# A change to a kernel

A Trainium2 kernel in raw Bass. Each change is traced through the code before it is run; then its result is given, and at the end why.

## The inputs

From the reference program:

~~~python
D_MODEL = 1024
BATCH = 1
SEQ = 512
DEPTH = 1
GDN_HEADS = 8
GDN_HEAD_DIM = 128
GDN_WIDTH = GDN_HEADS * GDN_HEAD_DIM
SSD_HEADS = 16
SSD_HEAD_DIM = 64
SSD_WIDTH = SSD_HEADS * SSD_HEAD_DIM
SSD_GROUPS = 2
SSD_STATE = 128
BC_WIDTH = SSD_GROUPS * SSD_STATE
MIX_WIDTH = GDN_WIDTH + SSD_WIDTH
CONV_K = 7
CHUNK = 64
N_EXPERTS = 16
EXPERT_FF = 512
EC_FACTOR = 2
EPS = 1e-6
DT_MIN = 1e-3
DT_MAX = 0.1
CONV_CH = 3 * GDN_WIDTH + SSD_WIDTH + 2 * BC_WIDTH
GATE_CH = GDN_WIDTH + SSD_WIDTH
SCALAR_CH = 4 * GDN_HEADS + 2 * SSD_HEADS
PROJ_OUT = CONV_CH + GATE_CH + SCALAR_CH
F32 = jnp.float32
DEPTH_2 = 2
HEAD_DIM = 64
MLA_HEADS = 6
MLA_NOPE = 64
MLA_ROPE = 32
MLA_V = 64
MLA_Q_LORA = 256
MLA_KV_LORA = 128
NSA_HEADS = 6
NSA_KV_HEADS = 2
NSA_GROUP = NSA_HEADS // NSA_KV_HEADS
NSA_BRANCHES = 3
CMP_LEN = 32
CMP_STRIDE = 16
CMP_HIDDEN = 128
SEL_LEN = 64
SEL_TOPK = 16
WINDOW = 512
SB_HEADS = 4
D_MIX = MLA_HEADS * MLA_V + NSA_HEADS * HEAD_DIM + SB_HEADS * HEAD_DIM
def setup_inputs(seed=0):
    out = dict(first_inputs(seed))
    for name, value in second_inputs(seed + 1).items():
        if name != "x":
            out[name + "_2"] = value
    return out
def setup_inputs(seed=0):
    import zlib
    import numpy as np
    out = dict(_drawn_inputs(seed))
    spreads = {}
    factors = {'conv_b': 3.464,
     'gdn_norm_w': 4.628,
     'ssd_D': 6.873,
     'ssd_norm_w': 3.528,
     'norm2_w': 3.378,
     'ffn1_norm_2': 4.707,
     'mix_norm_2': 4.656,
     'mla_q_norm_2': 8.0,
     'mla_kv_norm_2': 8.0,
     'nsa_gate_bias_2': 5.224,
     'nsa_cmp_pos_k_2': 8.0,
     'ffn2_norm_2': 5.405,
     'final_norm_2': 8.184,
     'nsa_cmp_pos_v_2': 4.308}
    for name, (base, spread) in spreads.items():
        noise = np.random.default_rng([zlib.crc32(name.encode()), seed]).standard_normal(out[name].shape)
        drawn = base * np.exp(spread * noise) if base else spread * noise
        out[name] = __import__('jax').numpy.asarray(drawn.astype(out[name].dtype))
    for name, factor in factors.items():
        out[name] = (out[name] * factor).astype(out[name].dtype)
    return out
~~~

## The kernel

This version passes the check below. Parts that the changes do not touch are left out, as marked.

~~~python
from contextlib import ExitStack, contextmanager
import concourse.bass as bass
import numpy as np
from concourse import mybir
F32 = mybir.dt.float32
F32R = mybir.dt.float32r
BF16 = mybir.dt.bfloat16
U8 = mybir.dt.uint8
ALU = mybir.AluOpType
ACT = mybir.ActivationFunctionType
AX = mybir.AxisListType.X
P = 128
T = 512
D = 1024
KD = D // P
NT = T // P
SLAB = 2048
SLOTS = 4
EPS = 1e-6
GH = 8
SH = 16
SG = 2
GK = 7
NG = GH + SH
NE = 16
# ... lines 26 to 28 left out
FT = FF // P
# ... lines 30 to 47 left out
        self.eng, self.sem, self.n = eng, sem, 0
# ... lines 49 to 52 left out
def cut(buf, at, *shape):
    n = int(np.prod(shape))
    flat = buf[:, at:at + n]
    if len(shape) == 1:
        return flat
    names = "abcd"[:len(shape)]
    return flat.rearrange(f"p ({' '.join(names)}) -> p {' '.join(names)}", **dict(zip(names, shape)))
# ... lines 60 to 65 left out
        ins = pe.matmul(out, weights(k), moving(k), start=(k == 0), stop=(k == n - 1))
    return ins
def columns(m, i, half, width=P):
    w = m.ring[:, i % SLOTS, :].rearrange("p (k n) -> p k n", k=KD)
    return lambda k: w[:, k, half * P:half * P + width]
def norm_stage(nc, m, name, src, gain, dst, tiles=KD, width=D):
    with stage(nc, m, name) as (block, sem):
        squared, summed, rooted, mean, chain = sem(5)
        sq = cut(m.norm_tmp, 0, 2, T)
# ... lines 75 to 112 left out
def resid_norm_stage(nc, m, name, gain, dst, renew=False):
# ... lines 114 to 116 left out
        gained, summed, mean, rooted, inverted, renewed, squared, folded = sem(8)
        rstd = cut(m.norm_tmp, 0, T)
        sq = cut(m.norm_tmp, 0, 2, T)
# ... lines 120 to 153 left out
def ffn_stage(nc, m, name, gain, slabs, scale):
    with ExitStack() as ctx:
# ... lines 156 to 161 left out
        gates, lift, rstd = sb("gates", 2, T, dt=F32), sb("lift", T, dt=F32)[:, :], m.squares
# ... lines 163 to 165 left out
        with stage(nc, m, name) as (block, sem):
# ... lines 167 to 269 left out
            def _(pe):
                def parts(out, w, q, x, start, stop):
                    pairs = ((w_hi, x[0]), (w_hi, x[1]), (w_lo, x[0]))
# ... lines 273 to 319 left out
def down_stage(nc, m, name, slabs, first, src, tiles, scale):
    n_slabs = tiles // 2
    with ExitStack() as ctx:
# ... lines 323 to 326 left out
        with stage(nc, m, name) as (block, sem):
            landed = sem(SLOTS)
            hi_done, split, used, banked, renewed, squared, folded = sem(7)
            sq = cut(m.norm_tmp, 0, 2, T)
# ... lines 331 to 378 left out
def constants():
# ... lines 380 to 387 left out
    def rope(rot, starts, width):
        half = rot // 2
        turn = np.zeros((P, P), np.float32)
# ... lines 391 to 409 left out
    lane = np.arange(P)
    side, direction = lane // 16 % 2, lane % 16 // 8
    c["lane"] = np.stack([(side == s) & (direction == d) for d in range(2) for s in range(2)], 1)
    levels = []
    for b in (1, 2, 4, 8, 16, 32, 64):
        low = (k // (2 * b) == j // (2 * b)) & (k % (2 * b) >= b) & (j % (2 * b) < b)
# ... lines 416 to 418 left out
def scalars_stage(nc, m, io):
# ... lines 420 to 424 left out
    flat = {n: s[n].rearrange("p t d h -> p t (d h)") for n in ("g", "step", "from_start", "to_end", "total")}
    soft = raw[:, :, 16:64]
    with stage(nc, m, "scalars") as (block, sem):
        loaded, projected, act_in, act_out, chain, summed = sem(6)
        @block.sync
        def _(sp):
            sp.dma_start(w, io["w_scal"]).then_inc(loaded, 16)
            sp.dma_start(bias, io["scal_bias"].partition_broadcast(P)).then_inc(loaded, 16)
            sp.dma_start(a_log, io["scal_a_log"].partition_broadcast(P)).then_inc(loaded, 16)
        @block.tensor
        def _(pe):
            pe.wait_ge(loaded, 48)
            for t in range(NT):
                ins = product(pe, m.ps[:, t, 0:64], lambda k: m.xT[:, k, tok(t)], lambda k: w[:, k, :])
            ins.then_inc(projected, 1)
# ... lines 440 to 446 left out
            ins.then_inc(summed, 1)
        @block.scalar
        def _(act):
            act.wait_ge(loaded, 48)
# ... lines 451 to 457 left out
            act.activation(flat["from_start"], cum, ACT.Exp).then_inc(act_out, 1)
            act.activation(flat["total"], m.ps[:, 5, 0:192].rearrange("p (t h) -> p t h", t=NT), ACT.Exp)
            act.activation(flat["to_end"], tmp, ACT.Exp).then_inc(act_out, 1)
        @block.vector
        def _(dve):
            link = Chain(dve, chain)
            dve.wait_ge(projected, 1)
# ... lines 465 to 474 left out
            dve.wait_ge(summed, 1)
# ... lines 476 to 479 left out
            dve.tensor_tensor(s["beta_decay"], s["beta"], s["from_start"][:, :, :, 0:GH], ALU.mult)
            dve.tensor_tensor(s["step_to_end"], s["step"][:, :, :, GH:], s["to_end"][:, :, :, GH:], ALU.mult)
TAPS = [GK // 2] + [j for j in range(GK) if j != GK // 2]
def convolve(dve, m, srcs, dsts, cols, projected, counts, steps, done):
    n = len(srcs)
    for i, tap in enumerate(TAPS):
        shift = tap - GK // 2
        for s, d, col, count in zip(srcs, dsts, cols, counts):
            if i == 0:
                dve.wait_ge(projected, count)
                ins = dve.tensor_scalar(d, s, col[:, tap:tap + 1], col[:, GK:GK + 1], ALU.mult, ALU.add)
            else:
                dve.wait_ge(steps, done + 1 - n)
# ... lines 493 to 495 left out
            ins.then_inc(steps, 1)
            done += 1
    return done
def mixer_tiles(nc, m, name, slabs, group, columns_in, n_conv, n_gate, c, gate, copies):
    tiles = n_conv + n_gate
    with stage(nc, m, name) as (block, sem):
        landed = sem(SLOTS)
        projected, steps, cols_in, gate_read, silued = sem(5)
        @block.sync
        def _(sp):
            sp.dma_start(m.cols, columns_in).then_inc(cols_in, 16)
            for i in range(tiles // 2):
                if i >= SLOTS:
                    sp.wait_ge(projected, 2 * (i - SLOTS + 1))
# ... lines 510 to 516 left out
        def _(pe):
            for n in range(tiles):
                if n % 2 == 0:
                    slab_landed(pe, landed, n // 2)
                if n >= 8:
                    pe.wait_ge(steps, 14)
                product(pe, m.ps[:, n % 8, :], columns(m, n // 2, n % 2), lambda k: m.xT[:, k, :])\
                    .then_inc(projected, 1)
        @block.vector
        def _(dve):
            dve.wait_ge(cols_in, 16)
            done = 0
            for a in range(0, n_conv, 2):
                two = (a, a + 1)
                done = convolve(dve, m, [m.ps[:, n, :] for n in two], [c[:, n, :] for n in two],
                                [m.cols[:, 8 * n:8 * n + 8] for n in two], projected,
                                [n + 1 for n in two], steps, done)
        @block.scalar
        def _(act):
            for n in range(n_conv):
                act.wait_ge(steps, 14 * (n // 2 + 1))
                act.activation(c[:, n, :], c[:, n, :], ACT.Silu)
            for n in range(n_gate):
                act.wait_ge(projected, n_conv + n + 1)
                act.activation(gate[:, n, :], m.ps[:, (n_conv + n) % 8, :], ACT.Silu)
def gdn_heads(nc, m, io):
    w = m.work
    c = cut(w, 0, 6, T)
    at = [8 * T]
    def four(n=4):
        piece = cut(w, at[0], n, NT, P)
        at[0] += n * T
        return piece
# ... lines 550 to 560 stand in the diff
    chains = [(d, hh) for d in range(2) for hh in range(2)]
    upto, after = (m.upto_f, m.upto_b), (m.after_f, m.after_b)
    pairs, low = GH // 2, 16
    levels = (4, 5, 6)
    stacked = lambda a: a.rearrange("p c t i -> p (c t) i").rearrange("p m (r s i) -> p r i s m", s=2, i=low)
    lanes = [cut(spare, 6 * T + n * T, low, 2 * low) for n in range(2)]
    diag, inv = cut(m.norm_tmp, 0, low, low), cut(m.norm_tmp, 256, low, low)
    outer = m.norm_tmp[:, 512:768]
    ub, ob, sb = (4, 7), (5, 0), (6, 1)
    flat = lambda a: a.rearrange("p t i -> p (t i)")
    wide = lambda col: col.unsqueeze(2).to_broadcast([P, NT, P])
    scal = lambda name, p, d, hh: m.scal[name][:, :, d, 2 * p + hh]
    by_chunk = lambda bank: m.ps[:, bank, :].rearrange("p (t i) -> p t i", t=NT)
# ... lines 574 to 580 stand in the diff
        added, o_squared, o_summed, o_shifted, o_rooted, o_scaled, out_done, chain = sem(8)
        @block.sync
        def _(sp):
            for p in range(pairs):
                if p:
                    sp.wait_ge(steps, 42 * p)
                sp.dma_start(m.cols, io["gdn_cols"][p]).then_inc(cols_in, 16)
                for s in range(4 * p, 4 * p + 4):
                    if s >= 2:
                        sp.wait_ge(projected, 2 * s - 2)
                    sp.dma_start(slab(s).rearrange("p k n -> p (k n)"), io["w_gdn"][s]).then_inc(landed[s % 2], 16)
# ... lines 592 to 606 stand in the diff
                    pool.memset(piece, 0.0).then_inc(cleared, 1)
        @block.tensor
        def _(pe):
            def tile(p, n):
                s = 4 * p + n // 2
                pe.wait_ge(landed[s % 2], 16 * (s // 2 + 1))
                if n >= 4:
                    pe.wait_ge(steps, 42 * p + 14 * (n // 2 - 1))
                elif p:
                    pe.wait_ge(nt_done, 4 * p)
                product(pe, m.ps[:, n % 4, :], lambda k: slab(s)[:, k, n % 2 * P:n % 2 * P + P],
                        lambda k: m.xT[:, k, :]).then_inc(projected, 1)
# ... lines 619 to 640 stand in the diff
                        for t in range(NT):
                            ins = pe.matmul(m.ps[:, i, tok(t)], nT[:, i, t, :], x[:, i, t, :], start=True,
                                            stop=True)
# ... lines 644 to 654 left out
            def recurrence(q):
# ... lines 656 to 661 left out
                for s in range(NT):
# ... lines 663 to 677 left out
                    if s < NT - 1:
# ... lines 679 to 682 left out
                        for i, (d, hh) in enumerate(chains):
                            ins = pe.matmul(m.ps[:, sb[e], tok(i)], k_out[:, i, chunk(s, d), :], u[:, e, i, :],
# ... lines 685 to 688 left out
                    for i, (d, hh) in enumerate(chains):
# ... lines 690 to 693 left out
                        ins = pe.matmul(m.ps[:, ob[e], tok(i)], u[:, e, i, :], dec[:, i, t, :], start=(s == 0),
                                        stop=True)
                    ins.then_inc(o_done, 1)
            def tokens(p):
                if p:
                    pe.wait_ge(o_read, 2 * NT * p)
# ... lines 700 to 706 stand in the diff
                        .then_inc(decays, 1)
                    pe.matmul(m.ps[:, 2 * i + 1, :], after[d], flat(gu[:, i, :, :]), start=True, stop=True)\
                        .then_inc(decays, 1)
                for i in range(4):
                    pe.wait_ge(laid_b, 4 * p + i + 1)
# ... lines 712 to 718 stand in the diff
                        ins = pe.transpose(m.ps[:, 4 + n, tok(t)], c[:, 2 + n, tok(t)], m.ident)
                    ins.then_inc(turned, 1)
                for i, (d, hh) in enumerate(chains):
# ... lines 722 to 727 left out
                for i, (d, hh) in enumerate(chains):
# ... lines 729 to 732 left out
            for p in range(pairs + 1):
                if p < pairs:
                    for n in range(8):
# ... lines 736 to 743 stand in the diff
                    inverse(p - 1)
                    recurrence(p - 1)
                if p < pairs:
                    tokens(p)
            pe.wait_ge(o_read, 2 * NT * pairs)
            out(pairs - 1)
        @block.scalar
        def _(act):
            def out_roots(q):
                for hh in range(2):
                    act.wait_ge(o_shifted, 2 * q + hh + 1)
                    act.activation(back[hh], back[hh], ACT.Sqrt).then_inc(o_rooted, 1)
            def out_squares(q):
                for hh in range(2):
                    act.wait_ge(added, 2 * q + hh + 1)
                    act.activation(back[hh], both[hh], ACT.Square).then_inc(o_squared, 1)
            def project(p):
# ... lines 761 to 780 stand in the diff
                        act.wait_ge(first, 12 * q + 4 * (l - 4) + i + 1)
                        act.activation(flat(xp[:, i, :, :]), m.ps[:, i, :], ACT.Copy).then_inc(copied, 1)
            def recurrence(q):
                for i in range(4):
                    act.wait_ge(w_done, 4 * q + i + 1)
                    act.activation(flat(minus_w[:, i, :, :]), m.ps[:, i, :], ACT.Copy, scale=-1.0)\
                        .then_inc(w_read, 1)
                if q:
                    act.wait_ge(out_done, 2 * q)
# ... lines 790 to 801 left out
            def tokens(p):
                for i in range(4):
                    for half, dst in ((0, q_dec), (1, dec)):
                        act.wait_ge(decays, 8 * p + 2 * i + half + 1)
# ... lines 806 to 815 stand in the diff
                if p < pairs:
                    tokens(p)
                if p:
                    out_squares(p - 1)
            out_roots(pairs - 1)
        @block.vector
        def _(dve):
            link = Chain(dve, chain)
# ... lines 824 to 839 stand in the diff
                if a == 0:
                    dve.wait_ge(cols_in, 16 * p + 16)
                    if p:
                        dve.wait_ge(qd_done, 4 * p)
                        dve.wait_ge(kb_done, 4 * p)
# ... lines 845 to 865 stand in the diff
                    rows = slice(32 * r, 32 * r + 32)
                    last = dve.transpose(got[rows], stacked(nT)[rows, r])
                link(last)
                link(dve.tensor_scalar(diag, half(got, 0), side(0, 0), None, ALU.mult))
                for d, s in ((0, 1), (1, 0), (1, 1)):
                    part = half(got, s) if d == 0 else turn(half(got, s))
                    link(dve.scalar_tensor_tensor(diag, part, side(d, s), diag, ALU.mult, ALU.add))
                link(dve.memset(inv, 0.0))
                link(dve.memset(inv.rearrange("p i j -> p (i j)")[:, 0:low * low:low + 1], 1.0))
                for j in range(low - 1):
                    n = low - 1 - j
                    rest = cut(outer, 0, n, j + 1)
# ... lines 878 to 883 stand in the diff
                        link(dve.tensor_scalar(half(lanes[n], s), own, side(0, s), None, ALU.mult))
                        link(dve.scalar_tensor_tensor(half(lanes[n], s), other, side(1, s), half(lanes[n], s),
                                                      ALU.mult, ALU.add))
                    for r in range(4):
                        rows = slice(32 * r, 32 * r + 32)
                        dve.transpose(stacked(dst)[rows, r], lanes[n][rows]).then_inc(updated, 1)
            def inverse(q):
                for l in levels:
                    for i, (d, hh) in enumerate(chains):
                        up, low_ = (m.upper, m.lower) if d == 0 else (m.lower, m.upper)
                        level = lambda mask: mask[:, l, :].unsqueeze(1).to_broadcast([P, NT, P])
                        dve.wait_ge(filled, 12 * q + 4 * (l - 4) + i + 1)
# ... lines 896 to 903 stand in the diff
                    dve.wait_ge(s_done, 3 * q + s + 1)
                    if s >= 2:
                        dve.wait_ge(o_done, NT * q + s)
                    for i, (d, hh) in enumerate(chains):
                        if s == 0:
                            ins = dve.tensor_copy(state[:, e, i, :], m.ps[:, sb[e], tok(i)])
                        else:
                            dve.wait_ge(s_read, 12 * q + 4 * (s - 1) + i + 1)
                            ins = dve.scalar_tensor_tensor(state[:, e, i, :], state[:, 1 - e, i, :],
                                                           m.scal["total"][:, chunk(s, d), d,
# ... lines 914 to 921 stand in the diff
            def tokens(p):
                for i, (d, hh) in enumerate(chains):
                    dve.wait_ge(rowed, 4 * p + i + 1)
                    dve.tensor_tensor(flat(kb[:, i, :, :]), c[:, 2 + hh, :], m.ps[:, i, :], ALU.mult)\
# ... lines 926 to 943 stand in the diff
                    dve.scalar_tensor_tensor(flat(nT[:, i, :, :]), m.ps[:, i, :], -1.0,
                                             flat(dec[:, i, :, :]), ALU.mult, ALU.mult).then_inc(nt_done, 1)
                for i, (d, hh) in enumerate(chains):
                    q = flat(q_dec[:, i, :, :])
                    dve.tensor_tensor(q, q, c[:, hh, :], ALU.mult).then_inc(qd_done, 1)
                for i in range(4):
                    dve.wait_ge(scored, 8 * p + 4 + i + 1)
                    dve.tensor_tensor(flat(dec[:, i, :, :]), flat(dec[:, i, :, :]), m.ps[:, 4 + i, :], ALU.mult)\
# ... lines 952 to 971 stand in the diff
                if p < pairs:
                    tokens(p)
            out_shift(pairs - 1)
            out_scale(pairs - 1)
def ssd_group(nc, m, io, g):
    w = m.work
    c, gate = cut(w, 0, 6, T), cut(w, 6 * T, 4, T)
    at = [10 * T]
    def piece(*shape):
        p = cut(w, at[0], *shape)
        at[0] += int(np.prod(shape))
# ... lines 983 to 989 left out
    gu = cut(m.norm_tmp, 0, 2, NT, P)
    cur = m.cur_ssd
    upto, after = (m.upto_f, m.upto_b), (m.after_f, m.after_b)
    heads = bass.ds(8 * g, 8)
# ... lines 994 to 999 left out
        turned, crossed = sem(2)
# ... lines 1001 to 1027 left out
    with stage(nc, m, "ssd_states") as (block, sem):
        fresh, chain = sem(2)
# ... lines 1030 to 1052 left out
    with stage(nc, m, "ssd_heads") as (block, sem):
        laid, decays, decayed, scored, y_done, chain, y_read = sem(7)
# ... lines 1055 to 1064 left out
        def _(pe):
            for j in range(5):
                for n in range(4 * j, 4 * j + 4) if j < 4 else ():
                    d = n % 2
                    flat = gu[:, n % 2, :, :].rearrange("p t i -> p (t i)")
# ... lines 1070 to 1072 left out
                    pe.matmul(m.ps[:, 2 * (n % 2), :], m.ones, flat, start=True, stop=True).then_inc(decays, 1)
# ... lines 1074 to 1125 left out
    with stage(nc, m, "ssd_norm") as (block, sem):
        squared, summed, mean, rooted, chain = sem(5)
        sq = cut(m.ring_flat, 0, 4, T)
        rstd = cut(m.norm_tmp, 0, T)
        @block.scalar
        def _(act):
            for i in range(4):
                act.activation(sq[:, i, :], y[:, i, :], ACT.Square).then_inc(squared, 1)
            act.wait_ge(mean, 1)
            act.activation(rstd, rstd, ACT.Sqrt).then_inc(rooted, 1)
        @block.tensor
        def _(pe):
            for i in range(4):
                pe.wait_ge(squared, i + 1)
                ins = pe.matmul(m.ps[:, 0, :], m.ones, sq[:, i, :], start=(i == 0), stop=(i == 3))
            ins.then_inc(summed, 1)
        @block.vector
        def _(dve):
            link = Chain(dve, chain)
            dve.wait_ge(summed, 1)
            dve.tensor_scalar(rstd, m.ps[:, 0, :], 1.0 / (4 * P), EPS, ALU.mult, ALU.add).then_inc(mean, 1)
            dve.wait_ge(rooted, 1)
            link(dve.reciprocal(rstd, rstd))
            for i in range(4):
                dve.scalar_tensor_tensor(m.mixed[:, 8 + 4 * g + i, :], y[:, i, :], m.cols[:, 52 + i:53 + i],
                                         rstd, ALU.mult, ALU.mult)
def experts(nc, m, io):
# ... lines 1153 to 1158 left out
    peak, total = cut(w, small + 256, NT), cut(w, small + 260, NT)
    top = cut(w, small + 264, 8)[0:NE]
    rest, chosen, ones_row, count = (cut(w, small + 288 + T * i, T)[0:NE] for i in range(4))
# ... lines 1162 to 1171 stand in the diff
            for t in range(NT):
                ins = product(pe, m.ps[:, 0, t * NE:(t + 1) * NE], lambda k: m.xT[:, k, tok(t)],
                              lambda k: router[:, k, :])
            ins.then_inc(logits, 1)
            pe.wait_ge(normed, 1)
# ... lines 1177 to 1179 left out
            pe.wait_ge(placed, 1)
            for t in range(NT):
                ins = pe.transpose(m.ps[:, 2, t * NE:(t + 1) * NE], chosen[:, tok(t)], m.ident[0:NE, 0:NE])
            ins.then_inc(back, 1)
        @block.scalar
        def _(act):
            act.wait_ge(shifted, 1)
            act.activation(affinity, affinity, ACT.Exp).then_inc(exped, 1)
        @block.vector
        def _(dve):
            link = Chain(dve, chain)
            link(dve.memset(ones_row, 1.0))
            dve.wait_ge(logits, 1)
            ps = m.ps[:, 0, 0:NT * NE].rearrange("p (t e) -> p t e", t=NT)
            link(dve.tensor_reduce(peak, ps, AX, ALU.max))
            dve.tensor_tensor(affinity, ps, by_expert(peak), ALU.subtract).then_inc(shifted, 1)
            dve.wait_ge(exped, 1)
            link(dve.tensor_reduce(total, affinity, AX, ALU.add))
            link(dve.reciprocal(total, total))
            dve.tensor_tensor(affinity, affinity, by_expert(total), ALU.mult).then_inc(normed, 1)
# ... lines 1200 to 1207 left out
            dve.tensor_scalar(chosen, count, -1.0, None, ALU.add).then_inc(placed, 1)
            dve.wait_ge(back, 1)
            dve.tensor_copy(slot_of, m.ps[:, 2, 0:NT * NE].rearrange("p (t e) -> p t e", t=NT))
    with stage(nc, m, "pick") as (block, sem):
        turned, copied, picked, weighted, gathered, put_done, freed, put_read = sem(8)
# ... lines 1213 to 1278 left out
    spare = m.xT[:, :, :].rearrange("p k t -> p (k t)")
# ... lines 1280 to 1282 left out
    pairs = NE // 2
    with stage(nc, m, "experts") as (block, sem):
        landed = sem(slots)
        used, silued, hidden, turned, turned_read, y_read = sem(6)
# ... lines 1287 to 1296 left out
        def _(pe):
# ... lines 1298 to 1300 left out
            def gate_or_up(i, part):
                for s in range(2):
                    at = 2 * (gate_done(i) - 2) + 4 * part + 2 * s
                    both = [slab(at + e).rearrange("p (k n) -> p k n", k=4) for e in range(2)]
# ... lines 1305 to 1310 left out
            def turn(i):
# ... lines 1312 to 1317 left out
            def down(i):
# ... lines 1319 to 1321 left out
                for s in range(2):
                    at = 2 * (down_done(i) - 2) + 2 * s
                    both = [slab(at + e).rearrange("p (r n) -> p r n", r=2) for e in range(2)]
# ... lines 1325 to 1369 left out
    with stage(nc, m, "scatter") as (block, sem):
        done, renewed, squared, folded = sem(4)
        sq = cut(m.norm_tmp, 0, 2, T)
# ... lines 1373 to 1389 left out
HD = 64
# ... lines 1391 to 1394 left out
GATES = 3 * NSA_H
# ... lines 1396 to 1406 left out
        b.projected = sb("projected", TILES2 * T)
        b.f = cut(b.projected, 0, TILES2, T)
        b.v = sb("values", NT, T)[:, :, :]
        b.gates = sb("gates", NT, GATES)[:, :, :]
# ... lines 1411 to 1433 left out
def project2(nc, m, b, slabs):
    n_slabs = 10
    x = m.ring[:, 2:4, :].rearrange("p s n -> p (s n)").rearrange("p (k t) -> p k t", k=KD)
    with ExitStack() as ctx:
# ... lines 1438 to 1441 left out
        with stage(nc, m, "mix_project") as (block, sem):
            landed = sem(2)
            x_hi_done, x_done, hi_done, split, projected, read_v, read_a = sem(7)
# ... lines 1445 to 1527 left out
def rope_stage(nc, m, name, tiles, tmp, after=None):
    with stage(nc, m, name) as (block, sem):
        turned, read, scaled, chain, done, swapped = sem(6)
# ... lines 1531 to 1563 left out
        landed, projected, read_v, read_a = sem(4)
# ... lines 1565 to 1608 left out
        blocks_in, hidden_done, cleared, cubed, tanhed, ready, small_done, chain = sem(8)
# ... lines 1610 to 1673 left out
def attention(nc, m, b, dst):
    units = attention_units()
    n_units, half = len(units), NSA_H // 2
# ... lines 1677 to 1695 left out
    with stage(nc, m, "attention") as (block, sem):
        scored, maxed, exped, scaled, turned, copied, summed, read = sem(8)
        cmp_scored, cmp_masked, cmp_shifted, cmp_exped, cmp_ready, chain = sem(6)
# ... lines 1699 to 1826 left out
        def _(dve):
            steps = 0
# ... lines 1829 to 1870 left out
            def compressed_scale(part):
# ... lines 1872 to 1879 left out
                gate = b.gates.rearrange("p t (j s n) -> p s j t n", s=2, n=3)[:, part, :, :, 0]
                at = marked(dve.tensor_tensor(total.rearrange("p (h t) -> p h t", t=NT),
# ... lines 1882 to 1888 left out
            gates = b.gates.rearrange("p t (h n) -> p t h n", n=3)[:, :, :, 0]
# ... lines 1890 to 1905 left out
def stick_breaking(nc, m, b, pair, dst):
    scale = HD ** -0.5
# ... lines 1908 to 1914 left out
    beta = lambda e, t: piece(1, e, t)
    rem = lambda e, t: piece(2, e, t)
    bank = lambda e, t: m.ps[:, NT * e + t, span(t)]
    with stage(nc, m, f"sticks_{pair}") as (block, sem):
        scored, absed, logged, rem_done, suffixed, added, exped, masked, summed, chain, scaled, mins = sem(12)
        @block.tensor
        def _(pe):
# ... lines 1922 to 1933 left out
            for e in range(2):
                h = 2 * pair + e
                pe.wait_ge(masked, NT * (e + 1))
# ... lines 1937 to 1940 left out
            ins.then_inc(summed, 1)
        @block.scalar
        def _(act):
            for n, (e, t) in enumerate(units):
                act.wait_ge(scored, n + 1)
                act.activation(rem(e, t), bank(e, t), ACT.Copy, scale=scale).then_inc(scaled, 1)
# ... lines 1947 to 1949 left out
            for n, (e, t) in enumerate(units):
                act.wait_ge(absed, n + 1)
                act.activation(soft(e, t), soft(e, t), ACT.Exp, scale=-1.0).then_inc(absed, 1)
# ... lines 1953 to 1955 left out
            for n, (e, t) in enumerate(units):
                act.wait_ge(added, n + 1)
                act.activation(beta(e, t), beta(e, t), ACT.Exp).then_inc(exped, 1)
        @block.vector
        def _(dve):
            link = Chain(dve, chain)
            for n, (e, t) in enumerate(units):
                dve.wait_ge(scaled, n + 1)
                dve.tensor_scalar(beta(e, t), rem(e, t), 0.0, None, ALU.min).then_inc(mins, 1)
# ... lines 1965 to 1971 left out
            for n, (e, t) in enumerate(units):
                dve.wait_ge(suffixed, n + 1)
                dve.tensor_tensor(beta(e, t), beta(e, t), bank(e, t), ALU.add).then_inc(added, 1)
            for n, (e, t) in enumerate(units):
                dve.wait_ge(exped, n + 1)
                own = b.sb[e][1][:, t, tok(t)]
                dve.tensor_tensor(own, own, strict, ALU.mult).then_inc(masked, 1)
            dve.wait_ge(summed, 1)
            dve.tensor_copy(dst[:, (MLA_H + NSA_H) // 2 + pair, :], m.ps[:, 0, :])
def mixer2(nc, m, io, l):
    slabs = io["w_mix2"][l]
    with mixer2_memory(nc, m) as b:
# ... lines 1984 to 1986 left out
        with nc.sbuf_tensor("mix2_turned", [P, KD, T], F32) as turned:
# ... lines 1988 to 2005 left out
def layer(nc, m, io, l):
    with stage(nc, m, "layer_in") as (block, sem):
        loaded = sem()
        @block.sync
        def _(sp):
            sp.dma_start(m.layer_cols, io["layer_cols"][l]).then_inc(loaded, 16)
            sp.dma_start(m.gate_bias, io["gate_bias"][l].partition_broadcast(P)).then_inc(loaded, 16)
            sp.wait_ge(loaded, 32)
    ffn_stage(nc, m, "ffn1", m.col["ffn1"], io["w_ffn1"][l], 0.5)
    mixer2(nc, m, io, l)
    ffn_stage(nc, m, "ffn2", m.col["ffn2"], io["w_ffn2"][l], 0.5)
def memory(nc, ctx):
    m = Buffers()
    def sb(name, *shape, dt=F32):
        return ctx.enter_context(nc.sbuf_tensor(name + "_sb", [P, *shape], dt))
    m.signals = [ctx.enter_context(nc.semaphore(f"signal_{i}")) for i in range(48)]
    m.ps = ctx.enter_context(nc.psum_tensor("psum", [P, 8, T], F32))
    m.resid = sb("resid", KD, T)
    m.squares = sb("squares", T)[:, :]
    floats, _ = constants()
    m.const = sb("const", sum(v.shape[1] for v in floats.values()))
    at = 0
    view = {}
    for n, v in floats.items():
        view[n] = m.const[:, at:at + v.shape[1]]
# ... lines 2031 to 2036 stand in the diff
    m.half_buf = sb("const_bf", 2, P, dt=BF16)
    m.ident_bf, m.causal_bf = m.half_buf[:, 0, :], m.half_buf[:, 1, :]
    m.gain_buf = sb("gains", GAIN_WIDTH)
    m.gains, at = {}, 0
# ... lines 2041 to 2045 left out
    m.col, at = {}, 0
# ... lines 2047 to 2055 left out
        m.xT = sb("normed", KD, T)
        m.ring_flat = sb("ring", SLOTS * SLAB)
        m.ring = m.ring_flat[:, :].rearrange("p (s n) -> p s n", s=SLOTS)
        m.mixed = sb("mixed", 2 * KD, T)
# ... lines 2060 to 2092 left out
def layout_first(a):
# ... lines 2094 to 2096 left out
    gate, z = 4608 + np.arange(D), 4608 + D + np.arange(D)
    s = 6656
    scal = np.concatenate([s + np.arange(16), s + 16 + np.arange(8), s + 32 + np.arange(16),
# ... lines 2100 to 2139 left out
def ffn_slabs(gate, up, down):
    k = D // P
    both = np.stack([gate.reshape(k, P, FT, P), up.reshape(k, P, FT, P)], 3)
    return np.concatenate([both.transpose(2, 1, 0, 3, 4).reshape(FT, P, SLAB), row_slabs(down)])
def layout_second(a):
    mix, cols = [], []
    z = lambda *s: np.zeros(s, np.float32)
    for l in range(LAYERS):
# ... lines 2148 to 2151 left out
        gate = np.concatenate([part["gate"], z(D, P - GATES)], 1)
# ... lines 2153 to 2176 left out
def layout_consts():
    floats, bytes_ = constants()
    return {"const_f": np.concatenate(list(floats.values()), 1), "level_masks": bytes_}
def start_stage(nc, m, io):
    x = cut(m.work, 0, NT, D)
    mask_in = cut(m.work, NT * D, m.masks.shape[1])
    with stage(nc, m, "start") as (block, sem):
        x_in, const_in, turned, renewed, squared, folded = sem(6)
        sq = cut(m.norm_tmp, 0, 2, T)
# ... lines 2186 to 2218 left out
        turned, copied_v, copied_a, stored = sem(4)
# ... lines 2220 to 2267 left out
def kernel(**inputs):
# ... lines 2269 to 2272 left out
    io = {n: nc.dram_tensor(n, v.shape, mybir.dt.from_np(v.dtype), kind="ExternalInput").ap()
          for n, v in arrays.items()}
    io["out"] = nc.dram_tensor("out", (T, D), F32, kind="ExternalOutput").ap()
# ... lines 2276 to 2278 left out
~~~

## The check

Each version is built for the chip and then run in the instruction-level simulator with its race detector on. The run must end, and the outputs must be finite and agree with the reference within bounds. A version can fail by a data race, a semaphore race, a deadlock, NaN or inf, wrong values, a read of memory that it has not written, or a refusal by the build. The simulator fills memory that was never written with NaN and refuses most reads of bytes that still belong to an earlier tile.

## Change 1, to the kernel above

~~~diff
--- before.py
+++ after.py
@@ -550,11 +550,14 @@
     k_in, k_out, v_in = four(), four(), four()
     q_dec, dec, nT, x, xt = four(), four(), four(), four(), four()
     kb = xp = cut(m.ring_flat, 0, 4, NT, P)
-    gu = sq = cut(m.ring_flat, 4 * T, 4, NT, P)
+    gu = k_sq = cut(m.ring_flat, 4 * T, 4, NT, P)
+    q_sq = cut(m.rope_tables, 0, 2, 2, T)
+    k_rows = cut(m.cur_buf, 0, 2, NT)
+    by_key = {n: cut(m.cur_buf, 8 + 16 * j, NT, 2, 2) for j, n in enumerate(("beta", "beta_decay", "to_end"))}
+    by_row = k_rows.rearrange("p h t -> p t h").unsqueeze(2).to_broadcast([P, NT, 2, 2])
     slab = lambda s: cut(m.ring_flat, 8 * T + s % 2 * SLAB, KD, 2 * P)
     spare = m.mixed[:, KD:, :].rearrange("p a b -> p (a b)")
     o = cut(spare, 0, 4, NT, P)
-    gates = (cut(w, 6 * T, 2, T), cut(spare, 4 * T, 2, T))
     minus_w, u, state = nT, x[:, 0:2, :, :], x[:, 2:4, :, :]
     both = [o[:, hh, :, :].rearrange("p t i -> p (t i)") for hh in range(2)]
     back = [o[:, 2 + hh, :, :].rearrange("p t i -> p (t i)") for hh in range(2)]
@@ -574,7 +577,7 @@
     chunk = lambda s, d: s if d == 0 else NT - 1 - s
     with stage(nc, m, "gdn") as (block, sem):
         landed = sem(2)
-        cols_in, projected, steps, silued, squared, summed, shifted, rooted, normed = sem(9)
+        cols_in, projected, steps, silued, q_squared, squared, summed, shifted, rooted, k_done = sem(10)
         laid_g, laid_b, decays, decayed, rowed, kb_done, turned, freed, qd_done, masked = sem(10)
         scored, nt_done, dec_done, cleared, first, copied, filled, updated = sem(8)
         w_done, w_read, u_done, u_read, o_done, o_read, s_done, s_read = sem(8)
@@ -592,15 +595,16 @@
         @block.gpsimd
         def _(pool):
             for p in range(pairs):
-                pool.wait_ge(normed, 4 * p + 4)
+                pool.wait_ge(summed, p + 1)
                 for i, (d, hh) in enumerate(chains):
                     pool.tensor_tensor(gu[:, i, :, :], upto[d].unsqueeze(1).to_broadcast([P, NT, P]),
                                        wide(scal("g", p, d, hh)), ALU.mult).then_inc(laid_g, 1)
+                pool.wait_ge(k_done, 3 * p + 3)
                 if p:
                     pool.wait_ge(filled, 12 * p)
                 for i, (d, hh) in enumerate(chains):
                     pool.tensor_tensor(kb[:, i, :, :], m.ident.unsqueeze(1).to_broadcast([P, NT, P]),
-                                       wide(scal("beta", p, d, hh)), ALU.mult).then_inc(laid_b, 1)
+                                       wide(by_key["beta"][:, :, d, hh]), ALU.mult).then_inc(laid_b, 1)
                 if p:
                     pool.wait_ge(o_done, NT * p)
                 for piece in (x, xt):
@@ -619,22 +623,28 @@
             def lengths(p):
                 if p:
                     pe.wait_ge(dec_done, 4 * p)
-                if p >= 2:
-                    pe.wait_ge(o_shifted, 2 * p - 2)
-                for n in range(4):
-                    pe.wait_ge(squared, 4 * p + n + 1)
-                    pe.matmul(m.ps[:, 4 + n, :], m.ones, flat(sq[:, n, :, :]), start=True, stop=True)\
-                        .then_inc(summed, 1)
+                for hh in range(2):
+                    pe.wait_ge(squared, 2 * p + hh + 1)
+                    for t in range(NT):
+                        at = hh * NT + t
+                        ins = pe.matmul(m.ps[:, 4, at:at + 1], k_sq[:, hh, t, :], m.ones[:, 0:1], start=True,
+                                        stop=True)
+                ins.then_inc(summed, 1)
             def out(q):
                 pe.wait_ge(dec_done, min(4 * q + 8, 4 * pairs))
                 for hh in range(2):
                     pe.wait_ge(o_squared, 2 * q + hh + 1)
-                    pe.matmul(m.ps[:, 6 + hh, :], m.ones, back[hh], start=True, stop=True).then_inc(o_summed, 1)
+                    pe.matmul(m.ps[:, 6 + hh, :], m.ones, q_sq[:, q % 2, hh, :], start=True, stop=False)
+                    pe.matmul(m.ps[:, 6 + hh, :], m.ones, back[hh], start=False, stop=True).then_inc(o_summed, 1)
             def inverse(q):
                 if q + 1 < pairs:
                     pe.wait_ge(steps, 42 * (q + 2))
                     pe.wait_ge(silued, 8 * (q + 2))
-                    pe.wait_ge(shifted, 4 * (q + 2))
+                    pe.wait_ge(shifted, q + 2)
+                    if q:
+                        pe.wait_ge(o_shifted, 2 * q)
+                else:
+                    pe.wait_ge(o_shifted, 2 * q)
                 for l in levels:
                     for i in range(4):
                         pe.wait_ge(updated, 28 * q + (8 if l == 4 else 8 * (l - 4) + 2 * i + 2))
@@ -700,7 +710,7 @@
                 else:
                     pe.wait_ge(steps, 42)
                     pe.wait_ge(silued, 8)
-                    pe.wait_ge(shifted, 4)
+                    pe.wait_ge(shifted, 1)
                 for i, (d, hh) in enumerate(chains):
                     pe.wait_ge(laid_g, 4 * p + i + 1)
                     pe.matmul(m.ps[:, 2 * i, :], m.ones, flat(gu[:, i, :, :]), start=True, stop=True)\
@@ -712,7 +722,6 @@
                     pe.wait_ge(decayed, 8 * p + i + 1)
                     pe.matmul(m.ps[:, i, :], m.ones, flat(kb[:, i, :, :]), start=True, stop=True)\
                         .then_inc(rowed, 1)
-                pe.wait_ge(normed, 4 * p + 4)
                 for n in range(4):
                     pe.wait_ge(decayed, 8 * p + 4 + n + 1)
                     for t in range(NT):
@@ -736,8 +745,7 @@
                         tile(p, n)
                         if n == 0 and p >= 2:
                             out(p - 2)
-                        if n == 5:
-                            lengths(p)
+                    lengths(p)
                 else:
                     out(p - 2)
                 if p:
@@ -761,20 +769,25 @@
                 for n in range(6):
                     act.wait_ge(steps, 42 * p + 14 * (n // 2 + 1))
                     act.activation(c[:, n, :], c[:, n, :], ACT.Silu).then_inc(silued, 1)
+                    if n == 1:
+                        act.wait_ge(silued, 8 * p + 2)
+                        if p >= 2:
+                            act.wait_ge(o_summed, 2 * (p - 1))
+                        for hh in range(2):
+                            act.activation(q_sq[:, p % 2, hh, :], c[:, hh, :], ACT.Square, scale=EPS ** 0.5 * P)\
+                                .then_inc(q_squared, 1)
                     if n == 3:
                         act.wait_ge(silued, 8 * p + 4)
                         if p:
                             act.wait_ge(decays, 8 * p)
-                        for j in range(4):
-                            act.activation(flat(sq[:, j, :, :]), c[:, j, :], ACT.Square).then_inc(squared, 1)
-                if p >= 2:
-                    act.wait_ge(out_done, 2 * (p - 1))
+                        for hh in range(2):
+                            act.activation(flat(k_sq[:, hh, :, :]), c[:, 2 + hh, :], ACT.Square)\
+                                .then_inc(squared, 1)
                 for n in range(2):
                     act.wait_ge(projected, 8 * p + 7 + n)
-                    act.activation(gates[p % 2][:, n, :], m.ps[:, 2 + n, :], ACT.Silu).then_inc(silued, 1)
-                for n in range(4):
-                    act.wait_ge(shifted, 4 * p + n + 1)
-                    act.activation(flat(sq[:, n, :, :]), flat(sq[:, n, :, :]), ACT.Sqrt).then_inc(rooted, 1)
+                    act.activation(m.mixed[:, 2 * p + n, :], m.ps[:, 2 + n, :], ACT.Silu).then_inc(silued, 1)
+                act.wait_ge(shifted, p + 1)
+                act.activation(k_rows, k_rows, ACT.Sqrt).then_inc(rooted, 1)
             def inverse(q):
                 for l in levels:
                     for i in range(4):
@@ -806,10 +819,10 @@
                         act.activation(flat(dst[:, i, :, :]), m.ps[:, 2 * i + half, :], ACT.Exp)\
                             .then_inc(decayed, 1)
             for p in range(pairs + 1):
+                if p < pairs:
+                    project(p)
                 if p >= 2:
                     out_roots(p - 2)
-                if p < pairs:
-                    project(p)
                 if p:
                     inverse(p - 1)
                     recurrence(p - 1)
@@ -824,16 +837,17 @@
             def out_shift(q):
                 for hh in range(2):
                     dve.wait_ge(o_summed, 2 * q + hh + 1)
-                    dve.tensor_scalar(back[hh], m.ps[:, 6 + hh, :], 1.0 / P, EPS, ALU.mult, ALU.add)\
-                        .then_inc(o_shifted, 1)
-            def out_scale(q):
-                for hh in range(2):
+                    dve.tensor_scalar(back[hh], m.ps[:, 6 + hh, :], 1.0 / P, EPS ** 2 * P, ALU.mult,
+                                      ALU.add).then_inc(o_shifted, 1)
+            def out_scale(q, heads=(0, 1)):
+                for hh in heads:
                     dve.wait_ge(o_rooted, 2 * q + hh + 1)
                     link(dve.reciprocal(back[hh], back[hh]))
                     dve.scalar_tensor_tensor(both[hh], both[hh], m.gains["gdn_norm"], back[hh], ALU.mult,
                                              ALU.mult).then_inc(o_scaled, 1)
                     dve.wait_ge(o_scaled, 2 * q + hh + 1)
-                    dve.tensor_tensor(m.mixed[:, 2 * q + hh, :], both[hh], gates[q % 2][:, hh, :], ALU.mult)\
+                    gate = m.mixed[:, 2 * q + hh, :]
+                    dve.tensor_tensor(gate, both[hh], gate, ALU.mult)\
                         .then_inc(out_done, 1)
             def conv(p, a):
                 two = (a, a + 1)
@@ -845,21 +859,19 @@
                 convolve(dve, m, [m.ps[:, n % 4, :] for n in two], [c[:, n, :] for n in two],
                          [m.cols[:, 8 * n:8 * n + 8] for n in two], projected, [8 * p + n + 1 for n in two],
                          steps, 42 * p + 7 * a)
-            def shift(p):
-                for n in range(4):
-                    dve.wait_ge(summed, 4 * p + n + 1)
-                    dve.tensor_scalar(flat(sq[:, n, :, :]), m.ps[:, 4 + n, :], EPS, None, ALU.add)\
-                        .then_inc(shifted, 1)
-            def scale(p, n):
-                r = flat(sq[:, n, :, :])
-                dve.wait_ge(rooted, 4 * p + n + 1)
-                link(dve.reciprocal(r, r))
-                dve.scalar_tensor_tensor(c[:, n, :], c[:, n, :], P ** -0.5 if n < 2 else 1.0, r, ALU.mult,
-                                         ALU.mult).then_inc(normed, 1)
-            def low_levels(q):
-                side = lambda d, s: m.lane[:, 2 * d + s:2 * d + s + 1]
-                turn = lambda a: a.rearrange("p i j -> p j i")
-                half = lambda a, s: a[:, :, s * low:(s + 1) * low]
+            def keys(p):
+                dve.wait_ge(summed, p + 1)
+                dve.tensor_scalar(k_rows, m.ps[:, 4, 0:2 * NT].rearrange("p (h t) -> p h t", h=2), EPS, None,
+                                  ALU.add).then_inc(shifted, 1)
+                dve.wait_ge(rooted, p + 1)
+                link(dve.reciprocal(k_rows, k_rows))
+                for n, dst in by_key.items():
+                    dve.tensor_tensor(dst, m.scal[n][:, :, :, 2 * p:2 * p + 2], by_row, ALU.mult)\
+                        .then_inc(k_done, 1)
+            side = lambda d, s: m.lane[:, 2 * d + s:2 * d + s + 1]
+            turn = lambda a: a.rearrange("p i j -> p j i")
+            half = lambda a, s: a[:, :, s * low:(s + 1) * low]
+            def invert_lanes(q):
                 got = lanes[0]
                 dve.wait_ge(nt_done, 4 * q + 4)
                 for r in range(4):
@@ -878,6 +890,7 @@
                     link(dve.tensor_tensor(rest, diag[:, j + 1:, j:j + 1].to_broadcast([P, n, j + 1]),
                                            inv[:, j:j + 1, 0:j + 1].to_broadcast([P, n, j + 1]), ALU.mult))
                     link(dve.tensor_tensor(inv[:, j + 1:, 0:j + 1], inv[:, j + 1:, 0:j + 1], rest, ALU.add))
+            def lay_blocks(q):
                 dve.wait_ge(cleared, 2 * q + 2)
                 for dst, n, own, other in ((x, 0, turn(inv), inv), (xt, 1, inv, turn(inv))):
                     for s in range(2):
@@ -896,8 +909,8 @@
                         dve.copy_predicated(xt[:, i, :, :], level(up), by_chunk(4 + i)).then_inc(updated, 1)
                         if l < 6:
                             dve.copy_predicated(x[:, i, :, :], level(low_), by_chunk(i)).then_inc(updated, 1)
-                    if q + 1 < pairs:
-                        scale(q + 1, l - 4)
+                    if q and l < 6:
+                        out_scale(q - 1, (l - 4,))
             def recurrence(q):
                 for s in range(NT - 1):
                     e = s % 2
@@ -914,8 +927,6 @@
                                                                            2 * q + hh:2 * q + hh + 1],
                                                            m.ps[:, sb[e], tok(i)], ALU.mult, ALU.add)
                         ins.then_inc(s_read, 1)
-                    if s == 0 and q + 1 < pairs:
-                        scale(q + 1, 3)
                 dve.wait_ge(o_read, 2 * NT * (q + 1))
                 for hh in range(2):
                     dve.tensor_tensor(both[hh], both[hh], back[hh], ALU.add).then_inc(added, 1)
@@ -926,18 +937,19 @@
                         .then_inc(kb_done, 1)
                 for i, (d, hh) in enumerate(chains):
                     dve.wait_ge(turned, 4 * p + hh + 1)
-                    dve.tensor_tensor(k_in[:, i, :, :], by_chunk(4 + hh), wide(scal("beta_decay", p, d, hh)),
+                    dve.tensor_tensor(k_in[:, i, :, :], by_chunk(4 + hh), wide(by_key["beta_decay"][:, :, d, hh]),
                                       ALU.mult).then_inc(freed, 1)
-                    dve.tensor_tensor(k_out[:, i, :, :], by_chunk(4 + hh), wide(scal("to_end", p, d, hh)),
+                    dve.tensor_tensor(k_out[:, i, :, :], by_chunk(4 + hh), wide(by_key["to_end"][:, :, d, hh]),
                                       ALU.mult).then_inc(freed, 1)
                     dve.wait_ge(turned, 4 * p + 2 + hh + 1)
                     dve.tensor_tensor(v_in[:, i, :, :], by_chunk(6 + hh), wide(scal("beta", p, d, hh)),
                                       ALU.mult).then_inc(freed, 1)
                 for i, (d, hh) in enumerate(chains):
                     dve.wait_ge(decayed, 8 * p + 2 * i + 2)
-                    dve.tensor_tensor(dec[:, i, :, :], dec[:, i, :, :],
-                                      upto[d].unsqueeze(1).to_broadcast([P, NT, P]), ALU.mult)\
-                        .then_inc(masked, 1)
+                    for t in range(NT):
+                        ins = dve.scalar_tensor_tensor(dec[:, i, t, :], dec[:, i, t, :], k_rows[:, hh, t:t + 1],
+                                                       upto[d], ALU.mult, ALU.mult)
+                    ins.then_inc(masked, 1)
                 for i, (d, hh) in enumerate(chains):
                     dve.wait_ge(scored, 8 * p + i + 1)
                     dve.wait_ge(masked, 4 * p + i + 1)
@@ -952,20 +964,17 @@
                         .then_inc(dec_done, 1)
             for p in range(pairs + 1):
                 if p:
-                    low_levels(p - 1)
-                if p >= 2:
-                    out_shift(p - 2)
+                    invert_lanes(p - 1)
                 if p < pairs:
                     conv(p, 0)
-                if p >= 2:
-                    out_scale(p - 2)
+                if p:
+                    lay_blocks(p - 1)
                 if p < pairs:
                     conv(p, 2)
                     conv(p, 4)
-                    shift(p)
-                if p == 0:
-                    for n in range(4):
-                        scale(0, n)
+                    keys(p)
+                if p >= 2:
+                    out_shift(p - 2)
                 if p:
                     inverse(p - 1)
                     recurrence(p - 1)
@@ -1162,10 +1171,12 @@
     xs = m.mixed[:, :, :].rearrange("p a b -> p (a b)").rearrange("p (k s) -> p k s", k=KD)
     by_expert = lambda a: a.unsqueeze(2).to_broadcast([P, NT, NE])
     with stage(nc, m, "route") as (block, sem):
-        loaded, logits, exped, shifted, normed, turned, placed, back, chain = sem(9)
+        loaded, logits, exped, shifted, normed, turned, placed, back, chain, tables = sem(10)
         @block.sync
         def _(sp):
             sp.dma_start(router, io["w_router"]).then_inc(loaded, 16)
+            sp.dma_start(m.rope_tables, io["const_f"][:, m.rope_at:m.rope_at + m.rope_width]).then_inc(tables, 16)
+            sp.wait_ge(tables, 16)
         @block.tensor
         def _(pe):
             pe.wait_ge(loaded, 16)
@@ -2031,6 +2042,10 @@
         at += v.shape[1]
     m.ident, m.ones, m.causal = view["ident"], view["ones"], view["causal"]
     m.upto_f, m.after_f, m.upto_b, m.after_b = (view[n] for n in ("upto_f", "after_f", "upto_b", "after_b"))
+    names = list(floats)
+    m.rope_at = sum(floats[n].shape[1] for n in names[:names.index("turn_mla")])
+    m.rope_width = 2 * (P + 2 * T)
+    m.rope_tables = m.const[:, m.rope_at:m.rope_at + m.rope_width]
     m.turn_mla, m.cos_mla, m.sin_mla = view["turn_mla"], view["cos_mla"], view["sin_mla"]
     m.turn_nsa, m.cos_nsa, m.sin_nsa = view["turn_nsa"], view["cos_nsa"], view["sin_nsa"]
     m.cmp_mask, m.cmp_any, m.slot, m.lane = view["cmp_mask"], view["cmp_any"], view["slot"], view["lane"]
~~~

### Trace

1. The hunks, in order.
- Views: `gu = k_sq` in the ring; `q_sq` is 2048 floats of `m.rope_tables`; `k_rows` and three `by_key` tables in `m.cur_buf[0:56]`; `gates` goes.
- Semaphores: `q_squared` and `k_done` added, `normed` removed.
- Pool: `gu` waits on `summed`; `kb` waits on `k_done` and takes `by_key["beta"]`.
- PE: `lengths` makes eight one-column products in bank 4; `out` adds a `q_sq` product in banks 6 and 7; `inverse` waits on `shifted` and `o_shifted`; the `normed` wait leaves `tokens`; `lengths` follows tile 7.
- ACT: squares of q and k, gates into `m.mixed[:, 2 * p + n, :]`, one root of `k_rows`, `out_roots` after `project`.
- DVE: `keys` replaces `shift` and `scale`; `low_levels` is split; `out_scale` enters `inverse`; `k_rows` enters the mask.
- `route`: a DMA reloads `m.rope_tables`; `memory` names that region.

2. Is the arithmetic kept? Earlier q was scaled by `P ** -0.5` over sqrt(|q|²+EPS). The output norm then gives o' / sqrt(mean(o'²) + EPS·P·(|q|²+EPS)), where o' uses raw q. The new sum holds (EPS^0.5·P·q)² = EPS·P²·q²; times 1/P that is EPS·P·|q|². The added constant is `EPS ** 2 * P`. The terms match exactly.

3. Is the key length applied once per use? `kb` gets it through the beta row, and `k_in` and `k_out` through `by_key`. The raw key on the partition side of both score products gets it from `k_rows[:, hh, t:t + 1]` in `dec`. The output product `u[:, e, i, :]` by `dec[:, i, t, :]` contracts over partitions, so `dec` has keys on partitions and the factor sits on the right axis. The beta row lies on free columns, so the other side of `nT` is already normal. `v_in` still takes plain beta. Nothing is doubled.

4. Shapes. `k_sq[:, hh, t, :]` is [128 channels, 128 tokens], and `m.ones[:, 0:1]` is [128, 1]; the output is 128 tokens by one column, `at` 0 to 7. Each product starts with start=True, which by the Trainium skill's PSUM page clears the bank's written bits but not data; no column accumulates, so earlier columns survive. `keys` reads `0:8` as h, t, matching `hh * NT + t`. `by_row` is [P, 4, 2, 2], as is the slice of `m.scal`.

5. Semaphore total: 2 + 10 + 10 + 8 + 8 + 8 = 46 against 48 signals. `route` takes 10. It fits.

6. Counts for k. p=0: `squared` 2, `summed` 1, `shifted` 1, `rooted` 1, `k_done` 3. p=2: `squared` 5 and 6, `summed` 3, `shifted` 3, `k_done` 9, which is 3·2+3. p=3: 8, 4, 4, 12. `inverse(q)` asks `shifted` q+2, so q=2 asks 4, from `keys(3)`. Every wait matches.

7. Can Pool overwrite `gu` too early? It waits `summed` p+1, raised by PE after reading `k_sq` and after the earlier `decays` products, which complete in program order on PE. ACT itself waits `decays` 8p before writing `k_sq`. Both directions are ordered.

8. Does DVE read `by_key` in `tokens` without a wait on its own writes? It first waits `rowed`; PE raises that after `laid_b`, and Pool raises that after `k_done` 3p+3. The same chain lets `keys(p+1)` overwrite the tables after Pool's read. `k_rows` is read after `link(dve.reciprocal(k_rows, k_rows))`. The read-after-write hazard that the Trainium skill describes for VectorE is covered.

9. The removed `normed` wait also covered the silu outputs. PE waits `silued` 8 at p=0, and 8(q+2) in `inverse(q)`, before `tokens(q+1)`. DVE inherits it through `rowed`.

10. `q_squared` is never waited on. Is `q_sq` ordered for PE? `o_squared` for q is raised by a later ACT instruction; ACT is strict FIFO by the skill, and that increment follows the earlier squares. Reuse of slot p%2 at p=2 waits `o_summed` 2, exactly `out(0)`; at p=3 it waits 4, `out(1)`. DVE's next `conv(p, 0)` overwrites c only after `rooted`, later on ACT than those squares.

11. Banks 6 and 7. `out(p - 2)` runs after tile 0 of p, with `dec_done` at 4p. `lengths(p)` now touches only bank 4, while DVE reads 6 and 7 late, after `keys(p)`. Next writer is `inverse(p - 1)`: q=1 (p=2) waits `o_shifted` 2, from `out_shift(0)`; q=2 waits 4; q=3 takes the else branch and waits 6. Each equals the count after `out_shift(p - 2)`. No bank is reused early.

12. Could the new order deadlock? At p=2, PE: tile 0, `out(0)`, tiles 1 to 7, `lengths(2)`. `out(0)` needs `o_squared`, raised at the end of ACT's p=1. ACT: `project(2)` needs `out(0)`, conv and `keys(2)`, then `out_roots(0)`. DVE: conv, `keys(2)`, `out_shift(0)`, then `inverse(1)`, whose `out_scale(0, ...)` needs `o_rooted`. ACT reaches those roots before its own `inverse(1)`. Tiles 6 and 7 need `steps` 42p+28, given by `conv(p, 2)`. At p=4 `project` and `keys` drop out, and the tail runs `out_shift(3)`, `out_roots(3)`, `out_scale(3)`. No cycle.

13. Output buffers: `recurrence(q)` on ACT waits `out_done` 2q; `out_scale(q-1)` ends at 2q within levels 4 and 5, before DVE's recurrence. `back` is thus free. Gates lie in mixed tiles 2p and 2p+1, below `spare`, and `o_rooted` orders their writes before DVE's read.

14. Split of `low_levels`: `conv(p, 0)` between the halves writes c only, not `inv` or `lanes`. `lay_blocks` keeps the `cleared` wait.

15. Rope region: 2·(128+1024) = 2304 floats hold 2048. `const_f` is concatenated in the dictionary order used for `rope_at`, so the reload restores the same columns, and `sp.wait_ge(tables, 16)` holds the stage. The dictionary's order around `turn_mla` is in left-out lines. `rope_stage` belongs to the second layers, after the experts.

16. `m.cur_buf` is not defined in printed lines. Does `cur_ssd` live in its first 56 floats while `gdn` runs? GDN's share at 64 floats would hold 56, but the deciding line is left out, so no fault follows.

17. Forecast: no printed fault. The riskiest new access is the late DVE read of banks 6 and 7, closed by `pe.wait_ge(o_shifted, 2 * q)`. The remaining doubt is overlap in `m.cur_buf`, which would give wrong values. A pass is expected.

Verdict before the run: it passes the check (chance of passing: 77 in 100).

### Result

The version passed the check. It also gave the right result on a Trainium2 chip.

## Why change 1 passed

A near version deadlocked:

~~~text
DeadlockException: Deadlock detected!
simulate(): machine quiescent with 17 timeline(s) still parked — deadlock:
  core 0 I-1177: parked on SemWait { wait: SyncWait { sync_type: semaphore, id: 105, ant_name: Some("signal_5"), wait_mode: sem_ge_imm, wait_value: Some(24), wait_reg: None }, receive_overhead_ns: 12 }
  core 0 I-2411: parked on SemWait { wait: SyncWait { sync_type: semaphore, id: 144, ant_name: Some("signal_44"), wait_mode: sem_ge_imm, wait_value: Some(2), wait_reg: None }, receive_overhead_ns: 4 }
[cut]
~~~

From that version to this one:

~~~diff
--- before.py
+++ after.py
@@ -559,5 +559,4 @@
     spare = m.mixed[:, KD:, :].rearrange("p a b -> p (a b)")
     o = cut(spare, 0, 4, NT, P)
-    gates = (cut(w, 6 * T, 2, T), cut(spare, 4 * T, 2, T))
     minus_w, u, state = nT, x[:, 0:2, :, :], x[:, 2:4, :, :]
     both = [o[:, hh, :, :].rearrange("p t i -> p (t i)") for hh in range(2)]
@@ -785,9 +784,7 @@
                             act.activation(flat(k_sq[:, hh, :, :]), c[:, 2 + hh, :], ACT.Square)\
                                 .then_inc(squared, 1)
-                if p >= 2:
-                    act.wait_ge(out_done, 2 * (p - 1))
                 for n in range(2):
                     act.wait_ge(projected, 8 * p + 7 + n)
-                    act.activation(gates[p % 2][:, n, :], m.ps[:, 2 + n, :], ACT.Silu).then_inc(silued, 1)
+                    act.activation(m.mixed[:, 2 * p + n, :], m.ps[:, 2 + n, :], ACT.Silu).then_inc(silued, 1)
                 act.wait_ge(shifted, p + 1)
                 act.activation(k_rows, k_rows, ACT.Sqrt).then_inc(rooted, 1)
@@ -850,5 +847,6 @@
                                              ALU.mult).then_inc(o_scaled, 1)
                     dve.wait_ge(o_scaled, 2 * q + hh + 1)
-                    dve.tensor_tensor(m.mixed[:, 2 * q + hh, :], both[hh], gates[q % 2][:, hh, :], ALU.mult)\
+                    gate = m.mixed[:, 2 * q + hh, :]
+                    dve.tensor_tensor(gate, both[hh], gate, ALU.mult)\
                         .then_inc(out_done, 1)
             def conv(p, a):
~~~

The change moves `out_roots(p - 2)` after `project(p)` on ACT, so nothing in `project` may wait for work that needs those roots. `out_done` is such work: `out_scale` first waits `o_rooted`.

The near version kept `act.wait_ge(out_done, 2 * (p - 1))` inside `project`, guarding reuse of `gates[p % 2]`. At p=2 it asks for 2, from `out_scale(0)`, whose roots ACT issues only after that wait. ACT waits on itself through DVE. DVE stops even before `out_scale(0)`: in `keys(2)` it waits `rooted` 3, which ACT also issues only after that wait.

Counting the `sem` calls in order, and supposing signals are dealt in that order, `signal_44` is `out_done` and `signal_5` is `silued`. The message shows waits for 2 and 24. Likely I-2411 is ACT's wait; I-1177 is PE's `pe.wait_ge(silued, 8 * (q + 2))` at q=1, starved because the third pair's gate silus never issue.

The passing line writes each gate to its own tile, `m.mixed[:, 2 * p + n, :]`, so no slot is reused and no such wait is needed. DVE multiplies in place into the same tile; its wait on `o_rooted` covers the gate's write, since ACT is strict FIFO by the Trainium skill. The deciding rule, from the code: ACT's queue may not hold a wait ahead of the instruction that leads to its increment. In the kernel before the change, `out_roots` came before `project` on ACT, and `out_shift(p - 2)` and `out_scale(p - 2)` came before `shift(p)` on DVE, so the same wait was met.

The trace in hindsight. The forecast was right. Step 12 decided it: it ran p=2 across PE, ACT and DVE and found `project(2)` needing `out(0)`, conv and `keys(2)` before `out_roots(0)`. Step 13 added that gates have own tiles. Neither named the removed `out_done` wait, the most delicate point of the reordering, so the risk is closed only in part; step 17 ranked banks 6 and 7 above it. Step 16 guessed a 64-float share of `m.cur_buf`, whose definition is left out, and step 15 left the dictionary order open. The result shows that neither doubt breaks the checked run.

To carry over. When a change moves an instruction later on an in-order queue, check each wait it now follows: none may depend, through other engines, on that instruction. A slot-reuse wait can become a cycle this way.
